# A change to a kernel

A Trainium2 kernel in Tile. Each change is traced through the code before it is run; then its result is given, and at the end why.

## The inputs

From the reference program:

~~~python
D_MODEL = 1024
BATCH = 1
SEQ = 128
DEPTH = 2
DEC_BATCH = 1
DEC_SEQ = 512
PAST_LEN = 128
GRID_W = 64
HEAD_DIM = 64
A_HEADS = 8
A_KV = 2
WINDOW = 128
B_HEADS = 4
B_DIM = 128
C_HEADS = 4
C_DK = 128
C_DV = 128
D_HEADS = 8
D_KV = 2
D_FF = 2816
Q_BLOCK = 128
MLSTM_CHUNK = 64
HGRN_CHUNK = 32
ROPE_THETA = 10000.0
N_EVEN = (DEPTH + 1) // 2
N_ODD = DEPTH // 2
ALPHA = (2 * DEPTH) ** 0.25
BETA = (8 * DEPTH) ** -0.25
EVEN_SIZES = (A_HEADS * HEAD_DIM, A_KV * HEAD_DIM, A_KV * HEAD_DIM,
              B_HEADS * B_DIM, B_HEADS * B_DIM, B_HEADS * B_DIM, 4 * B_HEADS, B_HEADS * B_DIM)
ODD_SIZES = (C_HEADS * C_DK, C_HEADS * C_DK, C_HEADS * C_DK, C_HEADS * C_DV, C_HEADS * C_DV,
             D_HEADS * HEAD_DIM, D_KV * HEAD_DIM, D_KV * HEAD_DIM)
EVEN_OUT = A_HEADS * HEAD_DIM + B_HEADS * B_DIM
ODD_OUT = C_HEADS * C_DV + D_HEADS * HEAD_DIM
NEG_INF = -1e30
F32 = jnp.float32
kernel_name = 'hybrid_diffusion_prefix_step'
~~~

The reference program's inputs, by name, type and shape:

~~~text
x_prompt: float32 [1, 128, 1024]
x_sample: float32 [1, 512, 1024]
c: float32 [1, 1024]
cache_a_k: float32 [1, 1, 128, 2, 64]
cache_a_v: float32 [1, 1, 128, 2, 64]
state_b_C: float32 [1, 1, 2, 4, 128, 128]
state_b_n: float32 [1, 1, 2, 4, 128]
state_b_m: float32 [1, 1, 2, 4]
state_c_S: float32 [1, 1, 2, 4, 128, 128]
cache_d_k: float32 [1, 1, 128, 2, 64]
cache_d_v: float32 [1, 1, 128, 2, 64]
c_ctx: float32 [1024]
ada_w: float32 [2, 1024, 9216]
ada_b: float32 [2, 9216]
ln_g: float32 [2, 3, 1024]
ln_b: float32 [2, 3, 1024]
ffn_w1: float32 [2, 2, 1024, 2816]
ffn_w3: float32 [2, 2, 1024, 2816]
ffn_w2: float32 [2, 2, 2816, 1024]
w_in_even: float32 [1, 1024, 2832]
w_out_even: float32 [1, 1024, 1024]
a_sink: float32 [1, 2, 4]
b_gate_bias: float32 [1, 4, 4]
b_norm_g: float32 [1, 4, 128]
w_in_odd: float32 [1, 1024, 3328]
w_out_odd: float32 [1, 1024, 1024]
c_lb_logits: float32 [2, 512]
c_norm_g: float32 [1, 4, 128]
d_q_norm: float32 [1, 64]
d_k_norm: float32 [1, 64]
~~~

## The kernel

This version passes the check below. Parts that the changes do not touch are left out, as marked.

~~~python
from contextlib import ExitStack
from itertools import islice
import numpy as np
import concourse.bass as bass
import concourse.tile as tile
from concourse import mybir
F32 = mybir.dt.float32
F32R = mybir.dt.float32r
I32 = mybir.dt.int32
U8 = mybir.dt.uint8
AF = mybir.ActivationFunctionType
ALU = mybir.AluOpType
AX = mybir.AxisListType
PSUM = bass.MemoryType.PSUM
P = 128
D = 1024
KD = 8
NS = 512
NT = 640
HALVES = ((0, 384), (384, 640))
HMAX = 384
CHUNKS = ((0, 1, 2), (3, 4))
SEGS = (((0, 384, 1),), ((384, 512, 1), (512, 640, 0)))
NF = 22
DEPTH = 2
ALPHA = (2 * DEPTH) ** 0.25
PIECES = (5, 5, 5, 4, 3)
NEG = -1e30
HD = 64
QSCALE = 0.125
BSCALE = 128.0 ** -0.5
class Arena:
    def __init__(self, t):
        self.t, self.pos = t, 0
    def take(self, n):
        self.pos += n
        return self.t[:, self.pos - n:self.pos]
class Net:
    def __init__(self, ctx, tc, ins, outs):
        self.tc, self.nc, self.i, self.o = tc, tc.nc, ins, outs
        pool = lambda n, b, **k: ctx.enter_context(tc.tile_pool(name=n, bufs=b, **k))
# ... lines 42 to 57 left out
    XN, HN = KD * NT + 16, 2 * KD * NT
    def new_x(self, load):
        t = self.xpool.tile([P, self.XN], F32, tag="x", name="x")
        self.x = t[:, :KD * NT].rearrange("p (k t) -> p k t", k=KD)
        if load:
            for a, b in HALVES:
                for k in range(KD):
                    self.nc.sync.dma_start(out=self.x[:, k, a:b], in_=self.xd[k, :, a:b])
    def new_h(self):
        h = self.hpool.tile([P, 2, KD, NT], F32R, tag="h", name="h")
        self.hh, self.hl = h[:, 0], h[:, 1]
    VN, YN, FN = 2048, 1284, 384
    def vt(self, shape, dtype=F32, name="v"):
        return self.cut(self.vp.tile([P, self.VN], dtype, tag="v", name=name), shape)
    def yt(self, shape, dtype=F32, name="y"):
        return self.cut(self.yp.tile([P, self.YN], dtype, tag="y", name=name), shape)
    def pair(self, name, v=False):
        t = (self.vt if v else self.yt)((2, NT), F32R, name)
        return t[:, 0], t[:, 1]
    def ft(self, n=384, name="f"):
        return self.fp.tile([P, self.FN], F32, tag="f", name=name)[:, :n]
    def sm(self, n, tag, bufs=4):
        return self.small.tile([P, n], F32, tag=tag, name=tag, bufs=bufs)
    @staticmethod
    def cut(t, shape):
        n = int(np.prod(shape))
        letters = "abcd"[:len(shape)]
        pat = f"p ({' '.join(letters)}) -> p {' '.join(letters)}"
        return t[:, :n].rearrange(pat, **dict(zip(letters, shape)))
    def bank(self, tag, name="ps"):
        return self.psum.tile([P, 512], F32, tag=tag, name=name)
    def pm(self, name="pm"):
        return self.bank("m", name)
    def act(self, out, in_, func=AF.Copy, **k):
        return self.nc.scalar.activation(out=out, in_=in_, func=func, **k)
    def tt(self, out, in0, in1, op):
        return self.nc.vector.tensor_tensor(out=out, in0=in0, in1=in1, op=op)
    def ts(self, out, in0, s1, op0, s2=None, op1=None):
        k = {} if op1 is None else {"op1": op1}
        return self.nc.vector.tensor_scalar(out=out, in0=in0, scalar1=s1, scalar2=s2, op0=op0, **k)
    def stt(self, out, in0, s, in1, op0, op1):
        return self.nc.vector.scalar_tensor_tensor(out=out, in0=in0, scalar=s, in1=in1, op0=op0, op1=op1)
    def mm(self, out, lhsT, rhs, start=True, stop=True):
        return self.nc.tensor.matmul(out=out, lhsT=lhsT, rhs=rhs, start=start, stop=stop)
    def tr(self, out, in_):
        self.nc.tensor.transpose(out, in_, self.ident[:in_.shape[0], :in_.shape[0]])
    def split(self, hi, lo, x):
        self.act(hi, x)
        self.tt(lo, x, hi.bitcast(F32), ALU.subtract)
    def spread_rows(self, out, cols):
        for n, c in enumerate(cols):
            self.mm(out, c.to_broadcast([P, out.shape[0]]), self.identr, n == 0, n == 1)
    def mm3(self, out, terms):
        n = len(terms)
        for i, (wh, wl, ah, al) in enumerate(terms):
            self.mm(out, wh, ah, i == 0, False)
            self.mm(out, wh, al, False, False)
            self.mm(out, wl, ah, False, i == n - 1)
    def unit(self, srcs, shape, pool=None):
        nc = self.nc
        raw = self.rawp.tile([P, 1024], F32, tag="raw", name="raw")
        letters = "abc"[:len(shape)]
        pat = f"p ({' '.join(letters)}) -> p {' '.join(letters)}"
        view = lambda t: t.rearrange(pat, **dict(zip(letters, shape)))
        for sel, src in srcs:
            nc.sync.dma_start(out=view(raw)[sel], in_=src)
        w = (self.vp.tile([P, 2, 1024], F32R, tag="v", name="wv") if pool == "v" else
             self.wp.tile([P, 2, 1024], F32R, tag="w", name="w"))
        self.split(w[:, 0], w[:, 1], raw)
        return view(w[:, 0]), view(w[:, 1])
    def col_unit(self, src, c0, pool=None):
        al = slice(None)
        return self.unit([(al, src[:, c0:c0 + P].rearrange("(k p) c -> p k c", p=P))], (KD, P), pool)
    def row_unit(self, src, pool=None):
        return self.unit([(slice(None), src)], (D,), pool)
    def pair_units(self, src, c0, c1):
        al = slice(None)
        return [self.unit([((al, al, j), src[q * 512:(q + 1) * 512, c:c + P].rearrange("(k p) c -> p k c", p=P))
                           for j, c in enumerate((c0, c1))], (4, 2, P)) for q in range(2)]
    def fill(self, n):
        self.due += n
        while self.due >= 1:
            self.due -= 1
            if self.filler is not None and next(self.filler, None) is None:
                self.filler = None
    def step(self, n=1):
        for _ in range(n):
            if self.pend is not None and next(self.pend, None) is None:
                self.pend = None
    def setup(self):
        nc, i = self.nc, self.i
        c = self.const
        self.ident = c.tile([P, P], F32, name="ident")
        nc.sync.dma_start(out=self.ident, in_=i["c_ident"])
        self.ones = c.tile([P, 1], F32, name="ones")
        nc.vector.memset(self.ones, 1.0)
        self.fold = c.tile([P, 32], F32, name="fold")
        nc.vector.tensor_reduce(out=self.fold, in_=self.ident.rearrange("p (a b) -> p b a", b=32), axis=AX.X, op=ALU.add)
        self.mean_w = c.tile([P, 1], F32, name="mean_w")
        nc.vector.memset(self.mean_w, 1.0 / D)
        self.identr = c.tile([P, P], F32R, name="identr")
        self.act(self.identr, self.ident)
        self.mhalf = c.tile([P, 8], F32, name="mhalf")
# ... lines 161 to 174 left out
        self.vec = c.tile([P, 272], F32, name="vec")
        self.stage = self.yp.tile([P, self.YN], F32, tag="y", name="vstage")
# ... lines 177 to 191 left out
        self.sc = c.tile([P, 16], F32, name="sc")
        self.act(self.sc, self.vec[:, 0:16], AF.Silu)
    def vectors(self, b):
        ps = self.pm()
        c = slice(b * P, (b + 1) * P)
        self.tr(ps[:, :P], self.stage[:, c])
        a, e = self.vused[b:b + 2]
        self.nc.vector.tensor_copy(out=self.vec[:, a:e], in_=ps[:, :e - a])
    def v(self, name, o, n):
        a = self.voff[name] + o
        return self.vec[:, a:a + n]
    def load_x(self, hf, tiles):
        nc = self.nc
        for t in tiles:
            src = self.i["x_sample"][0, t * P:(t + 1) * P] if t < 4 else self.i["x_prompt"][0]
            raw = self.yp.tile([P, self.YN], F32, tag="y", name="rawx")[:, :1024]
# ... lines 208 to 215 left out
    def start(self, out):
# ... lines 217 to 221 left out
        b1 = self.small.tile([P, 2, KD], F32, tag="b1", name="b1", bufs=1)
        ab = self.v("ada_b0", 0, 16).rearrange("p (a m) -> p a m", a=2)
# ... lines 224 to 265 left out
    def ada_step(self, acc, rows, k):
        for c, t in enumerate(acc):
            sc = self.sc[:, 8 * c + k:8 * c + k + 1]
            if k == 0:
                self.ts(t, rows, sc, ALU.mult)
            else:
                self.stt(t, rows, sc, t, ALU.mult, ALU.add)
    def ada(self, out, l, s, parts):
        nc = self.nc
        np_ = len(parts)
        sums = self.small.tile([P, 3, 2, 32], F32, tag="sums", name="sums", bufs=1)
        for part in parts:
            for h in range(2):
                c0 = (3 * s + part) * D + h * 512
                acc = self.modp.tile([P, 1024], F32, tag="acc", name="acc", bufs=1)
                for k2 in range(4):
                    raw = self.rawp.tile([P, 1024], F32, tag="raw", name="rawa")
# ... lines 283 to 288 left out
                tr = self.rawp.tile([P, 1024], F32, tag="raw", name="acct")
# ... lines 290 to 306 left out
    def affine(self, mod, g, b):
        gb = self.modp.tile([P, 2, 2, KD], F32, tag="gb", name="gb")
        br = lambda a: a[:, None, :].to_broadcast([P, 2, KD])
        self.tt(gb[:, 0], mod[:, 1], br(g), ALU.mult)
        self.tt(gb[:, 1], mod[:, 1], br(b), ALU.mult)
        self.tt(gb[:, 1], gb[:, 1], mod[:, 0], ALU.add)
        a = self.modp.tile([P, 2, KD], F32, tag="agb", name="agb")
        self.ts(a[:, 0], g, ALPHA, ALU.mult)
        self.ts(a[:, 1], b, ALPHA, ALU.mult)
        return gb, a
    def spread(self, hf, k, xn, sc, bi):
        a, b = HALVES[hf]
        h = self.ft(b - a, "h")
        for s, e, c in SEGS[hf]:
            self.act(h[:, s - a:e - a], xn[:, s - a:e - a], AF.Identity, scale=sc[:, c, k:k + 1], bias=bi[:, c, k:k + 1])
        self.split(self.hh[:, k, a:b], self.hl[:, k, a:b], h)
# ... lines 323 to 345 left out
    def norm(self, hf, sums, gb, agb, spill):
# ... lines 347 to 352 left out
        hl = self.small.tile([P, 2, 2, 4], F32R, tag="rnp", name="rnp")
# ... lines 354 to 371 left out
    def norm_out(self, hf, sums, rows):
# ... lines 373 to 375 left out
        for n, t in enumerate(CHUNKS[hf]):
            yo = self.rawp.tile([P, 1024], F32, tag="raw", name="yo")
# ... lines 378 to 388 left out
    def out_half(self, *a):
        gen = self.out_steps(*a)
        while True:
            try:
                next(gen)
            except StopIteration as e:
                return e.value
# ... lines 396 to 419 left out
    def ffn_units(self, l, j, f, v):
        return [self.col_unit(self.i[n][l, j], f * P, "v" if v else None) for n in ("ffn_w1", "ffn_w3")]
# ... lines 422 to 439 left out
        def load(f):
            if f < NF and f not in units:
                v = f == NF - 1 or not first and (f == 0 or f == 1 and j == 1)
                units[f] = self.ffn_units(l, j, f, v)
# ... lines 444 to 480 left out
    def proj(self, *a):
        for _ in self.proj_steps(*a):
            pass
    def proj_steps(self, w, c0, evac, pool=None):
        wh, wl = self.col_unit(w, c0, pool)
        for hf, (a, b) in enumerate(HALVES):
            p = self.bank("a1", "pj")
            self.mm3(p[:, :b - a], [(wh[:, k], wl[:, k], self.hh[:, k, a:b], self.hl[:, k, a:b]) for k in range(KD)])
            evac(hf, p[:, :b - a])
            yield
# ... lines 491 to 504 left out
    def proj_pair(self, w, c0, c1, evac):
        us = self.pair_units(w, c0, c1)
        for t in range(5):
            p = self.bank("a1", "pn")
            o = p[:, :256]
            c = slice(t * P, (t + 1) * P)
            for k in range(KD):
                wh, wl = (u[:, k % 4].rearrange("p a b -> p (a b)") for u in us[k // 4])
                self.mm(o, self.hh[:, k, c], wh, k == 0, False)
                self.mm(o, self.hl[:, k, c], wh, False, False)
                self.mm(o, self.hh[:, k, c], wl, False, k == KD - 1)
            evac(t, o.rearrange("p (a b) -> p a b", a=2))
            yield
    def rope(self, out, src, o0, n):
        cs = self.cossin
        t1, t2 = self.ft(n, "t1"), self.ft(n, "t2")
        self.nc.vector.stream_shuffle(out=t2, in_=src, mask=[(j + 16) % 32 for j in range(32)])
        self.tt(t1, src, cs[:, 0, o0:o0 + n], ALU.mult)
        self.nc.gpsimd.tensor_tensor(out=t2, in0=t2, in1=cs[:, 1, o0:o0 + n], op=ALU.mult)
        self.nc.gpsimd.tensor_tensor(out=out, in0=t1, in1=t2, op=ALU.add)
    def att_keys(self, kk, kT, g):
        p0, o0 = 64 * g, 64 * (1 - g)
        kh, kl = kk[:, 0], kk[:, 1]
        for n in range(2):
            c = slice(384 * n, 384 * n + 384)
            src = kT[n][p0:p0 + 64]
            self.act(kh[p0:p0 + 64, c], src)
            self.act(kh[o0:o0 + 64, c], src)
            self.tt(kl[p0:p0 + 64, c], src, kh[p0:p0 + 64, c].bitcast(F32), ALU.subtract)
            self.tt(kl[o0:o0 + 64, c], src, kh[p0:p0 + 64, c].bitcast(F32), ALU.subtract)
# ... lines 535 to 544 left out
        def put(d, src):
            self.split(vv[d][:, :, 0], vv[d][:, :, 1], src.rearrange("p (g d) -> p g d", g=2))
# ... lines 547 to 558 left out
    def out_rows(self, src, dst):
        ps = self.pm()
        self.tr(ps[:, :P], src)
        st = self.ft(P, "st")
        self.act(st, ps[:, :P])
        self.nc.sync.dma_start(out=dst, in_=st)
    def q_stack(self, st, q):
        for hd in range(2):
            p0, o0 = 64 * hd, 64 * (1 - hd)
            for (a, b), qh in zip(HALVES, q):
                src = qh[p0:p0 + 64]
                self.act(st[p0:p0 + 64, hd, a:b], src, scale=QSCALE)
                self.stt(st[o0:o0 + 64, hd, a:b], src, QSCALE, st[p0:p0 + 64, hd, a:b].bitcast(F32),
                         ALU.mult, ALU.subtract)
    def att_probs(self, q, ks, tiles, masks, nsink, room, out, rs=None):
        nc = self.nc
        mx, nm, su = self.sm(8, "mx"), self.sm(4, "nm"), self.sm(12, "su")
        def scores(o, hd, t0, t1):
            for n, k in enumerate(ks):
                self.mm(o, q[:, hd], k[:, t0 * P:t1 * P], n == 0, n == 1)
        def minus(c):
            if rs is not None:
                self.stt(nm[:, c], mx[:, c], -1.0, rs[:, c], ALU.mult, ALU.mult)
            elif nsink is None:
                self.ts(nm[:, c], mx[:, c], -1.0, ALU.mult)
            else:
                self.stt(nm[:, c], mx[:, c], -1.0, nsink[:, c], ALU.mult, ALU.min)
        scale = lambda hd: 1.0 if rs is None else rs[:, hd:hd + 1]
        two = []
        if len(tiles) == 1:
            p = self.bank("a2", "s1")
            for hd in range(4):
                scores(p[:, hd * P:(hd + 1) * P], hd, tiles[0], tiles[0] + 1)
            nc.vector.tensor_reduce(out=mx[:, 0:4], in_=p.rearrange("p (a b) -> p a b", a=4), op=ALU.max, axis=AX.X)
            minus(slice(0, 4))
            for hd in range(4):
                r = room[hd][0][:, 0:P]
                self.act(r, p[:, hd * P:(hd + 1) * P], AF.Exp, bias=nm[:, hd:hd + 1], scale=scale(hd),
                         accum_out=su[:, hd:hd + 1])
                out.append([r])
            yield
        else:
            for hd in range(4):
                pos, parts, at = 0, [], []
                for r in room[hd]:
# ... lines 604 to 607 left out
                    n = len(parts)
                    p = self.bank(("a2", "b")[n if len(room[hd]) > 1 else hd % 2], "s1")
                    o = 0
                    while o < len(ts):
# ... lines 612 to 627 left out
                for n, (p, r) in enumerate(parts):
                    self.act(r, p, AF.Exp, bias=nm[:, c], scale=scale(hd), accum_out=su[:, 4 * n + hd:4 * n + hd + 1])
                if len(parts) > 1:
                    two.append(hd)
# ... lines 632 to 637 left out
        if nsink is not None:
            self.tt(su[:, 8:12], nm, nsink, ALU.subtract)
            self.act(su[:, 8:12], su[:, 8:12], AF.Exp)
            self.tt(su[:, 0:4], su[:, 0:4], su[:, 8:12], ALU.add)
# ... lines 642 to 675 left out
    def attention(self, kT, vv, queries, spec, yds, room, nsink=None):
        ar = Arena(self.xpool.tile([P, self.XN], F32R, tag="x", name="att"))
        st = ar.take(4 * NT).rearrange("p (a b) -> p a b", a=4)
        kk = ar.take(2 * 768).rearrange("p (a b) -> p a b", a=2)
        pr = self.wp.tile([P, 2, 2, 512], F32R, tag="w", name="pr")
        pr = [(pr[:, n, 0], pr[:, n, 1]) for n in range(2)]
        ks = kk[:, 0], kk[:, 1]
        qs, rq = yield from queries(0)
        for n in range(10):
            g, j = divmod(n, 5)
            if j == 0:
                self.att_keys(kk, kT, g)
                for b in range(2):
                    self.q_stack(st[:, 2 * b:2 * b + 2], qs[b])
            tiles, masks = spec[j]
            probs = []
            yield from self.att_probs(st[:, :, j * P:(j + 1) * P], ks, tiles, masks,
                                      None if nsink is None else nsink[:, 4 * g:4 * g + 4], room, probs,
                                      None if rq is None else rq[:, j])
            if n == 4:
                qs, rq = yield from queries(1)
            self.att_out(g, j, tiles, probs, vv, pr, yds[g])
    def head_out(self, hs, gate, g, yt, scale=1.0):
        nc = self.nc
        rss = []
        for ch in CHUNKS:
# ... lines 702 to 704 left out
            for n, c in enumerate(ch):
                self.act(junk, hs[c], AF.Square, scale=scale, accum_out=ss[:, n:n + 1])
            self.ts(ss[:, :k], ss[:, :k], 1.0 / 128.0, ALU.mult, 1e-6, ALU.add)
            rs = self.sm(4, "hrs")
            nc.gpsimd.tensor_tensor(out=rs[:, :k], in0=ss[:, :k], in1=self.mhalf[:, :k], op=ALU.pow)
            rss.append(rs)
        for (a, b), ch, rs in zip(HALVES, CHUNKS, rss):
            yield
            yn = self.ft(b - a, "yn")
            for n, c in enumerate(ch):
                self.stt(yn[:, n * P:(n + 1) * P], hs[c], rs[:, n:n + 1], gate[:, c], ALU.mult, ALU.mult)
            yield
            ps = self.pm("ho")
            for n in range(len(ch)):
                self.tr(ps[:, n * P:(n + 1) * P], yn[:, n * P:(n + 1) * P])
            y = self.ft(b - a, "yh")
            self.act(y, ps[:, :b - a], scale=g)
            self.split(yt[0][:, a:b], yt[1][:, a:b], y)
    def out_group(self, wo, grp, acts, mod, tail=None):
        ws = [self.row_unit(wo[(4 * grp + f) * P:(4 * grp + f + 1) * P]) for f in range(4)]
        for hf in range(2):
            s = self.out_half(ws, acts, hf, mod, tail is not None, "a1")
            if tail is not None:
                self.step(10)
                tail(hf, s)
    def out_group_steps(self, wo, grp, acts, mod):
        ws = [self.row_unit(wo[(4 * grp + f) * P:(4 * grp + f + 1) * P]) for f in range(4)]
        for hf in range(2):
            yield from self.out_steps(ws, acts, hf, mod, False, "a1")
    def pairs(self, src, vs):
        out = []
        for n, v in enumerate(vs):
            out.append(self.pair("yp", v))
            self.split(*out[-1], src[:, n])
        return out
    @staticmethod
    def weave(*gens):
        gens = list(gens)
        while gens:
            for e in list(gens):
                for _ in range(e[1]):
                    if next(e[0], e) is e:
                        gens.remove(e)
                        break
    def even(self, mod, tail):
        nc, i = self.nc, self.i
        w, wo = i["w_in_even"][0], i["w_out_even"][0]
        mc = Arena(self.fp.tile([P, self.FN], F32, tag="f", name="mc"))
        t = [self.vt((2048,), F32, "rows") for _ in range(2)]
        t = [u[:, n * NT:(n + 1) * NT] for u in t for n in range(3)]
        t.append(self.rawp.tile([P, 1024], F32, tag="raw", name="rows")[:, :NT])
        rows = self.mlstm_rows(mc, t, w)
        gates = next(rows)
        E = Arena(self.wp.tile([P, self.VN], F32, tag="w", name="E"))
        er = [E.take(512) for _ in range(2)]
        self.cossin = E.take(1024).rearrange("p (a b) -> p a b", a=2)
        nc.sync.dma_start(out=self.cossin, in_=i["c_rope"])
        kT = [self.ft(384, "kT") for _ in range(2)]
        vT = [self.ft(b - a, "vT") for a, b in HALVES]
        def ev_rope(dst):
            def f(hf, p):
                n = 384 if hf == 0 else P
                self.rope(dst[hf][:, :n], p[:, :n], HALVES[hf][0], n)
                if hf == 1:
                    self.act(dst[1][:, -P:], p[:, P:2 * P])
            return f
        def head_room(h, vas):
            t = self.vt((2048,), F32, "mi")
            n = max(0, h - 1) * 5 * (P + 1)
            return [t[:, q * NT:(q + 1) * NT] for q in range(3)] + [vas[:, n:n + 5 * (P + 1)]]
# ... lines 775 to 782 left out
        bm = self.modp.tile([P, 1024], F32, tag="acc", name="bm", bufs=1)
        nc.sync.dma_start(out=bm[:, 0:2 * P], in_=i["c_band"].rearrange("p a b -> p (a b)"))
        band = bm[:, 0:2 * P].rearrange("p (a b) -> p a b", a=2)
        nsink = bm[:, 2 * P:2 * P + 8]
        nc.sync.dma_start(out=nsink, in_=i["a_sink"].rearrange("o g h -> o (g h)").to_broadcast([P, 8]))
        self.ts(nsink, nsink, -1.0, ALU.mult)
        yds = [self.yt((2, NT), F32, "yd") for _ in range(2)]
        def queries(g):
            qs = [[self.ft(e - a, "q") for a, e in HALVES] for _ in range(2)]
            for n, q in enumerate(qs):
                yield from self.proj_steps(w, (2 * g + n) * P, ev_rope(q), "v")
            return qs, None
# ... lines 795 to 802 left out
        def projections(room, cols):
            yield from self.mlstm_in(room, cols, w, 0, heads)
            vas = self.vt((2048,), F32, "va")
            for h in range(1, 4):
                room = head_room(h, vas)
                yield from self.mlstm_in(room, self.mlstm_cols(room, h), w, h, heads)
        proj = projections(room, cols[len(ahead):])
        room = [[er[0]], [er[1]], [bm[:, 384:896]], [self.ft(384, "pq"), bm[:, 896:1024]]]
        self.weave((self.attention(kT, vv, queries, spec, yds, room, nsink), 1), (rows, 1),
                   (islice(proj, 5 + 2 * 9), 1))
        st = self.mrows
        yb = []
        def both(ar, h):
            return [(self.mlstm_head(n, heads[n], [ar.take(NT) for _ in range(3)] + [ar.take(NS)], yb, n % 2 == 1, *st), 1)
                    for n in (h, h + 1)]
        ya = self.pairs(yds[0], (False, False)) + self.pairs(yds[1][:, 0:1], (False,))
        ar = Arena(self.xpool.tile([P, self.XN], F32, tag="x", name="xarena"))
# ... lines 820 to 822 left out
        ar = Arena(self.hpool.tile([P, self.HN], F32, tag="h", name="harena"))
        self.weave(*both(ar, 2))
        self.out_group(wo, 0, ya, mod)
        self.new_h()
        self.out_group(wo, 1, yb, mod, tail)
    def mlstm_rows(self, mc, t, w):
        nc, i = self.nc, self.i
        pair = self.pair("ma")
        tmp = Arena(self.ft(384, "mtmp"))
        raw = tmp.take(P).rearrange("p (k c) -> p k c", k=KD)
        nc.sync.dma_start(out=raw, in_=w[:, 2304:2320].rearrange("(k p) c -> p k c", p=P))
        wg = self.wp.tile([P, 2, 1024], F32R, tag="w", name="wg")
        nc.gpsimd.memset(wg.bitcast(F32), 0.0)
        wgv = wg.rearrange("p a (k c) -> p a k c", k=KD)
        sgn = tmp.take(1)
        nc.gpsimd.memset(sgn[0:64], -1.0)
        nc.gpsimd.memset(sgn[64:128], 1.0)
        gbias = tmp.take(1)
        nc.gpsimd.memset(gbias, 0.0)
        m0 = tmp.take(1)[0:64]
        nc.gpsimd.memset(m0, 0.0)
        for q, src in enumerate((0, 2, 1, 3)):
            r = raw[:, :, 4 * src:4 * src + 4]
            self.split(wgv[:, 0, :, 32 * q:32 * q + 4], wgv[:, 1, :, 32 * q:32 * q + 4], r)
            nc.sync.dma_start(out=gbias[32 * q:32 * q + 4], in_=i["b_gate_bias"][0, src].rearrange("(h o) -> h o", o=1))
        for d in range(2):
            nc.sync.dma_start(out=m0[32 * d:32 * d + 4], in_=i["state_b_m"][0, 0, d].rearrange("(h o) -> h o", o=1))
        z, gi, e, u, d, D0 = (a[0:64] for a in t[:6])
        rt = t[6]
        ma = t[0]
        mu = ma[0:64]
        def evac(hf, p):
            a, b = HALVES[hf]
            self.act(gi[:, a:b], p[0:64], AF.Identity, bias=gbias[0:64])
            self.act(z[:, a:b], p[64:128], AF.Identity, bias=gbias[64:128])
        yield (wgv[:, 0], wgv[:, 1]), evac
        self.act(e, z, AF.Abs)
        self.act(e, e, AF.Exp, scale=-1.0)
        self.ts(u, e, 1.0, ALU.add)
        self.ts(d, u, -1.0, ALU.add, 1e-30, ALU.max)
        nc.vector.reciprocal(out=d, in_=d)
        self.tt(e, e, d, ALU.mult)
        self.act(u, u, AF.Ln)
        self.tt(e, e, u, ALU.mult)
        self.stt(z, z, 0.0, e, ALU.min, ALU.subtract)
        yield
        F, B = slice(0, 4), slice(32, 36)
        rmask, bc = u, d
        nc.gpsimd.memset(rmask, 1.0)
        nc.gpsimd.memset(rmask[F, ::P], 0.0)
        nc.gpsimd.memset(rmask[B, P - 1::P], 0.0)
        for t in (bc, D0):
            nc.gpsimd.memset(t, 0.0)
        scan = nc.vector.tensor_tensor_scan
        scan(out=bc[F], data0=rmask[F], data1=z[F], initial=0.0, op0=ALU.mult, op1=ALU.add)
        scan(out=bc[B, ::-1], data0=rmask[B, ::-1], data1=z[B, ::-1], initial=0.0, op0=ALU.mult, op1=ALU.add)
        nc.gpsimd.memset(mu, 0.0)
        self.tt(rt[0:64], gi, bc, ALU.subtract)
        nc.vector.tensor_copy(out=D0[F, P:NS:P], in_=bc[F, P - 1:NS - P:P])
        nc.vector.tensor_copy(out=D0[B, P - 1:NS - P:P], in_=bc[B, P:NS:P])
# ... lines 883 to 885 left out
        scan(out=mu[B, NT - 1:NS - 1:-1], data0=D0[B, NT - 1:NS - 1:-1], data1=rt[B, NT - 1:NS - 1:-1],
             initial=0.0, op0=ALU.add, op1=ALU.max)
        scan(out=mu[B, NS - 1::-1], data0=D0[B, NS - 1::-1], data1=rt[B, NS - 1::-1], initial=m0[B],
             op0=ALU.add, op1=ALU.max)
        yield
        mp = tmp.take(5)[0:64]
        nc.gpsimd.memset(mp, 0.0)
        mn = tmp.take(5)[0:64]
        nc.gpsimd.memset(mn, 0.0)
        self.tt(mn[F], bc[F, P - 1::P], mu[F, P - 1::P], ALU.add)
        self.tt(mn[B], bc[B, ::P], mu[B, ::P], ALU.add)
        nc.vector.tensor_copy(out=mp[F, 0:1], in_=m0[F])
        nc.vector.tensor_copy(out=mp[F, 1:4], in_=mn[F, 0:3])
        nc.vector.tensor_copy(out=mp[B, 3:4], in_=m0[B])
        nc.vector.tensor_copy(out=mp[B, 0:3], in_=mn[B, 1:4])
        c5 = lambda t: t.rearrange("p (c t) -> p c t", c=5)
        self.tt(c5(e), mp[:, :, None].to_broadcast([64, 5, P]), c5(mu), ALU.subtract)
        self.act(ma[64:128], e, AF.Exp)
        self.act(pair[0], ma, scale=sgn)
        self.stt(pair[1], ma, sgn, pair[0].bitcast(F32), ALU.mult, ALU.subtract)
        self.tt(gi, bc, mu, ALU.add)
        self.act(rt[64:128], gi, AF.Exp, scale=-1.0)
        for dr in range(2):
            nc.sync.dma_start(out=self.o["new_state_b_m"][0, 0, dr].rearrange("(h o) -> h o", o=1),
                              in_=mn[32 * dr:32 * dr + 4, 4:5])
        yield
        yield
        col = mc.take(80).rearrange("p (c q) -> p c q", c=5)
        for hf, ch in enumerate(CHUNKS):
            ps = self.pm()
            for n, c in enumerate(ch):
                self.tr(ps[:, n * P:(n + 1) * P], rt[:, c * P:(c + 1) * P])
            pv = ps[:, :len(ch) * P].rearrange("p (c q r) -> p c q r", q=4, r=32)
            for n, c in enumerate(ch):
                self.act(col[:, c].rearrange("p (q r) -> p q r", q=4), pv[:, n, :, 0:4])
        tri = mc.take(2 * P).rearrange("p (a b) -> p a b", a=2)
        nc.sync.dma_start(out=tri, in_=i["c_tri"])
        self.mrows = pair, col, tri
    def mlstm_cols(self, ar, h):
        sl = lambda t, hf: t[:, HALVES[hf][0]:HALVES[hf][1]]
        return [(768 + h * P, lambda hf, p: self.act(sl(ar[0], hf), p)),
                (1280 + h * P, lambda hf, p: self.act(sl(ar[1], hf), p, scale=BSCALE))]
    def mlstm_in(self, ar, cols, w, h, heads):
        nc = self.nc
        qT, kT = ar[0:2]
        so, va = (t.rearrange("p (c t) -> p c t", c=5) for t in ar[2:4])
        for col in cols:
            yield from self.proj_steps(w, *col)
        def ev(t, p):
            self.act(va[:, t, 0:P], p[:, 0])
            self.act(so[:, t], p[:, 1], AF.Tanh, scale=0.5)
        nc.gpsimd.memset(va[:, :, P:P + 1], 1.0)
        heads.append((qT, kT, va, so))
        yield from self.proj_pair(w, 1792 + h * P, 2320 + h * P, ev)
        nc.gpsimd.tensor_scalar(out=ar[2], in0=ar[2], scalar1=0.5, scalar2=0.5, op0=ALU.mult, op1=ALU.add)
    def mlstm_head(self, h, ins, temps, yb, in_v, ma, col, tri):
        nc, i = self.nc, self.i
        qT, kT, va, so = ins
        c5 = lambda t: t.rearrange("p (c t) -> p c t", c=5)
        kn, hs, W = c5(temps[0]), c5(kT), temps[1:3]
        qps = (temps[3], qT)
        for hf, ch in enumerate(CHUNKS):
            ps = self.pm()
            for n, c in enumerate(ch):
                self.tr(ps[:, n * P:(n + 1) * P], kT[:, c * P:(c + 1) * P])
            self.act(kn[:, ch[0]:ch[-1] + 1], ps[:, :len(ch) * P].rearrange("p (c t) -> p c t", t=P))
        ws = self.sm(10, "ws", 2).rearrange("p (a b) -> p a b", a=2)
        for hf, ch in enumerate(CHUNKS):
            a, b = HALVES[hf]
            kq = self.bank("a2", "kq")
            for n, c in enumerate(ch):
                cc = slice(c * P, (c + 1) * P)
                self.mm(kq[:, n * P:(n + 1) * P], kT[:, cc], qT[:, cc])
            for dr in range(2):
                r = 32 * dr + h
                nmu = self.bank("b", "nmu")
                for q in range(2):
                    self.mm(nmu[:, :b - a], self.identr[0:64, r:r + 1].to_broadcast([64, P]), ma[q][0:64, a:b], q == 0, q == 1)
                for n, c in enumerate(ch):
                    self.stt(W[dr][:, c * P:(c + 1) * P], nmu[:, n * P:(n + 1) * P], col[:, c, 4 * dr + h:4 * dr + h + 1],
                             tri[:, dr], ALU.add, ALU.min)
                self.act(W[dr][:, a:b], W[dr][:, a:b], AF.Exp)
                last = P - 1 if dr == 0 else 0
                nc.vector.tensor_copy(out=ws[:, dr, ch[0]:ch[-1] + 1],
                                      in_=W[dr][:, a:b].rearrange("p (c t) -> p c t", t=P)[:, :, last])
                self.tt(W[dr][:, a:b], W[dr][:, a:b], kq[:, :b - a], ALU.mult)
            yield
        dec = self.sm(8, "dec").rearrange("p (a b) -> p a b", a=2)
        for dr in range(2):
            r = 32 * dr + h
            last = P - 1 if dr == 0 else 0
            for hf in range(2):
                a, b = (0, 384) if hf == 0 else (384, 512)
                ab = self.pm("ab")
                for q in range(2):
                    self.mm(ab[:, :b - a], self.identr[64:128, 64 + r:64 + r + 1].to_broadcast([64, P]),
                            ma[q][64:128, a:b], q == 0, q == 1)
                self.tt(qps[dr][:, a:b], qT[:, a:b], ab[:, :b - a], ALU.mult)
                nc.vector.tensor_copy(out=dec[:, dr, a // P:b // P],
                                      in_=ab[:, :b - a].rearrange("p (c t) -> p c t", t=P)[:, :, last])
        two = lambda name: self.ft(2 * P + 4, name).rearrange("p (a b) -> p a b", a=2)
        C = two("C")
        for dr in range(2):
            nc.sync.dma_start(out=C[:, dr, 0:P], in_=i["state_b_C"][0, 0, dr, h])
            nc.sync.dma_start(out=C[:, dr, P:P + 1], in_=i["state_b_n"][0, 0, dr, h].rearrange("(p o) -> p o", o=1))
        em = col.rearrange("p c q -> p (c q)")
        for n in range(5):
            cs = (n, 3 - n) if n < 4 else (4, 4)
            num = self.bank("b", "num")[:, :2 * P + 2].rearrange("p (a b) -> p a b", a=2)
            for dr, c in enumerate(cs):
                cc = slice(c * P, (c + 1) * P)
                self.mm(num[:, dr], W[dr][:, cc], va[:, c, 0:P + 1], True, c == 4)
                if c < 4:
                    self.mm(num[:, dr], qps[dr][:, cc], C[:, dr, 0:P + 1], False, True)
            e0, e1 = (16 * c + 8 + 4 * dr + h for dr, c in enumerate(cs))
# ... lines 1001 to 1004 left out
            for dr, c in enumerate(cs):
                if n < 2 or n == 4 and dr == 0:
                    self.act(hs[:, c], num[:, dr, 0:P], scale=den[:, 2 + dr:3 + dr])
                else:
                    self.stt(hs[:, c], num[:, dr, 0:P], den[:, 2 + dr:3 + dr], hs[:, c], ALU.mult, ALU.add)
            if n != 3:
                kw = two("kw")
                dC = self.pm("dC")[:, :2 * P + 2].rearrange("p (a b) -> p a b", a=2)
                for dr, c in enumerate(cs):
                    self.act(kw[:, dr, 0:P], kn[:, c], scale=ws[:, dr, c:c + 1])
                    self.mm(dC[:, dr], kw[:, dr, 0:P], va[:, c, 0:P + 1])
                C2 = two("C2")
                if n < 4:
                    for dr, c in enumerate(cs):
                        self.stt(C2[:, dr, 0:P + 1], C[:, dr, 0:P + 1], dec[:, dr, c:c + 1], dC[:, dr], ALU.mult, ALU.add)
                    C = C2
                else:
# ... lines 1022 to 1026 left out
            yield
        yb.append(self.pair("yb", in_v))
        yt = yb[-1]
        yield from self.head_out([hs[:, c] for c in range(5)], so, self.v("b_norm_g", h, 1), yt)
    def odd(self, mod, tail):
# ... lines 1032 to 1034 left out
        E = Arena(self.wp.tile([P, self.VN], F32, tag="w", name="E"))
        er = [E.take(256) for _ in range(4)]
        self.cossin = E.take(1024).rearrange("p (a b) -> p a b", a=2)
        nc.sync.dma_start(out=self.cossin, in_=i["c_rope"])
        Z = Arena(self.modp.tile([P, 1024], F32, tag="acc", name="oc", bufs=1))
        hsel, bsel, gq, room5 = Z.take(2), Z.take(P)[0:2], Z.take(2), Z.take(NT)
        nc.sync.dma_start(out=hsel, in_=i["c_hsel"])
        nc.sync.dma_start(out=bsel, in_=i["c_bsel"])
# ... lines 1043 to 1047 left out
        def normed(c0, dst, which, pool=None):
            segs = (((0, 384, 0),), ((0, P, 0), (P, 2 * P, dst[1].shape[-1] - P)))
            def ev(hf, p):
# ... lines 1051 to 1061 left out
                self.ts(rs[:, :nch], pv[:, 0:nch], 1e-6, ALU.add)
                nc.gpsimd.tensor_tensor(out=rp[:, :nch], in0=rs[:, :nch], in1=self.mhalf[:, 0:nch], op=ALU.pow)
                def rest():
                    pt = self.bank("a2", "qrt")
# ... lines 1066 to 1071 left out
                    for s, e, o in segs[hf]:
                        d = dst[hf][:, o:o + e - s]
                        self.stt(d, d, gq[:, which:which + 1], pb[:, s:e], ALU.mult, ALU.mult)
                    n = 384 if hf == 0 else P
                    self.rope(dst[hf][:, :n], dst[hf][:, :n], a, n)
                return rest
            return self.col_unit(w, c0, pool), ev
        def query(c0, dst, rq, b):
            def ev(hf, p):
                a, ch = HALVES[hf][0], CHUNKS[hf]
                nch = 2 * len(ch)
                self.act(dst[hf], p, scale=gq[:, 0:1])
                sq = self.ft(HALVES[hf][1] - a, "qsq")
                self.act(sq, p, AF.Square)
# ... lines 1086 to 1090 left out
                two = lambda t: t[:, :nch].rearrange("p (c h) -> p c h", h=2)
                nc.gpsimd.tensor_tensor(out=rq[:, ch[0]:ch[-1] + 1, 2 * b:2 * b + 2], in0=two(rs), in1=two(self.mhalf), op=ALU.pow)
                n = 384 if hf == 0 else P
                self.rope(dst[hf][:, :n], dst[hf][:, :n], a, n)
            return self.col_unit(w, c0, "v"), ev
        new_rq = lambda: self.small.tile([P, 20], F32, tag="rq", name="rq", bufs=2).rearrange("p (c h) -> p c h", c=5)
# ... lines 1097 to 1107 left out
        def queries(g):
            qs, rq = ([], new_rq()) if g else ([q0], rq0)
            while len(qs) < 2:
                q = [self.ft(e - a, "q") for a, e in HALVES]
                (wh, wl), ev = query(2560 + (2 * g + len(qs)) * P, q, rq, len(qs))
                qs.append(q)
                for hf, (a, b) in enumerate(HALVES):
                    p = self.bank(("a1", "b")[hf], "pj")
                    self.mm3(p[:, :b - a], [(wh[:, k], wl[:, k], self.hh[:, k, a:b], self.hl[:, k, a:b]) for k in range(KD)])
                    ev(hf, p[:, :b - a])
                    yield
            return qs, rq
        spec = [([0, 1, 2, 3, 4], None)] * 4 + [([5], None)]
        heads = []
        def projections(room, cols):
            yield from self.hgrn_in(room, cols, w, 0, heads)
            left = []
            for h in range(1, 4):
                t = [self.vt((3, NT), F32, "hi") for _ in range(1 if len(left) == 2 else 2)]
                if not left:
                    room, left = [t[0][:, 2], t[0][:, 0:2], t[1][:, 0], t[1][:, 1]], [t[1][:, 2]]
                elif len(left) == 1:
                    room, left = [left[0], t[0][:, 0:2], t[0][:, 2], t[1][:, 0]], [t[1][:, 1:3], None]
                else:
                    room = [t[0][:, 0], left[0], t[0][:, 1], t[0][:, 2]]
                yield from self.hgrn_in(room, self.hgrn_cols(room, h, lb), w, h, heads)
        proj = projections(room, cols[len(ahead):])
        room = [[self.ft(384, "pq"), r] for r in er]
        lmask = self.fp.tile([P, 4 * self.FN], U8, tag="f", name="lmask")[:, :160].rearrange("p (a b) -> p a b", a=5)
        wide = self.rawp.tile([P, 1024], I32, tag="raw", name="wide")[:, :160].rearrange("p (a b) -> p a b", a=5)
        nc.sync.dma_start(out=wide, in_=i["c_lmask"])
        nc.gpsimd.tensor_copy(out=lmask, in_=wide)
        self.weave((self.attention(kT, vv, queries, spec, yds, room), 1), (islice(proj, 2 * 2 + 5), 1))
        yc = []
        def head(ar, n):
            return self.hgrn_head(n, heads[n], [ar.take(4 * NT)] + [ar.take(NT) for _ in range(2)], yc, lmask, n == 3), 1
        yd = self.pairs(yds[0], (False, False)) + self.pairs(yds[1][:, 0:1], (False,))
        xt = self.xpool.tile([P, self.XN], F32, tag="x", name="xarena")
# ... lines 1146 to 1149 left out
        self.weave(head(Arena(self.hpool.tile([P, self.HN], F32, tag="h", name="harena")), 3),
# ... lines 1151 to 1153 left out
    def lower_bound(self):
# ... lines 1155 to 1158 left out
        self.tt(m, lg[:, 0], lg[:, 1], ALU.max)
        self.tt(e, lg, m[:, None, :].to_broadcast([P, 2, 4]), ALU.subtract)
        self.act(e, e, AF.Exp)
        lb = self.sm(8, "lb").rearrange("p (l h) -> p l h", l=2)
# ... lines 1163 to 1168 left out
    def hgrn_cols(self, room, h, lb):
        qT, f = room[0:2]
        f1, f0 = f[:, 0], f[:, 1]
        def evq(hf, p):
            a, b = HALVES[hf]
            self.act(qT[:, a:b], p, AF.Tanh, scale=0.5)
            self.stt(qT[:, a:b], qT[:, a:b], 1.0, p, ALU.add, ALU.mult)
        def evf(f):
            def ev(hf, p):
                a, b = HALVES[hf]
                self.act(f[:, a:b], p, AF.Tanh, scale=0.5)
                self.ts(f[:, a:b], f[:, a:b], lb[:, 1, h:h + 1], ALU.mult, lb[:, 0, h:h + 1], ALU.add)
            return ev
        return [(h * P, evq), (512 + h * P, evf(f1)), (1024 + h * P, evf(f0))]
    def hgrn_in(self, room, cols, w, h, heads):
        qT, f = room[0:2]
        v, gt = (r.rearrange("p (c t) -> p c t", c=5) for r in room[2:4])
        for n, col in enumerate(cols):
            yield from self.proj_steps(w, *col, "v" if h == 0 and n < 2 else None)
        def evv(t, p):
            self.act(v[:, t], p[:, 0])
            self.act(gt[:, t], p[:, 1], AF.Tanh, scale=0.5)
            self.stt(gt[:, t], gt[:, t], 1.0, p[:, 1], ALU.add, ALU.mult)
        heads.append((qT, f, v, gt))
        yield from self.proj_pair(w, 1536 + h * P, 2048 + h * P, evv)
    def hgrn_head(self, h, ins, temps, yc, lmask, in_v):
        nc, i = self.nc, self.i
        qT, ft, v, gt = ins
        qk = temps[0].rearrange("p (d t) -> p d t", d=4)
        base = qk[:, 0, 0:1]
        Q, K = (qk[:, 1], qk[:, 2]), (qk[:, 3], qk[:, 0])
        S, kcs = qT, temps[1:3]
        ff = ft.rearrange("p d t -> p (d t)")
        view = lambda t, off, *ap: bass.AP(tensor=t.tensor, offset=t.offset + off, ap=[t.ap[0]] + [list(a) for a in ap])
        self.act(qk[:, 0::3], ft, AF.Identity, scale=-1.0, bias=1.0)
        self.tt(view(base, 2 * NT, (-NT, 2), (1, NT)), ft, qT[:, None, :].to_broadcast([P, 2, NT]), ALU.mult)
        kc = kcs[1]
        self.tt(kc, K[0], K[1], ALU.add)
        D = self.ft(160, "diag").rearrange("p (c t) -> p c t", c=5)
# ... lines 1208 to 1212 left out
        for lev in range(7):
# ... lines 1214 to 1242 left out
            if lev < 5:
                nc.vector.copy_predicated(out=D, mask=lmask[:, lev, None, :].to_broadcast([P, 5, 32]), data=ps)
            tot = ff[:, :4 * nb].rearrange("p (n two) -> p n two", two=2)
            self.tt(ff[:, :2 * nb], tot[:, :, 0], tot[:, :, 1], ALU.mult)
# ... lines 1247 to 1293 left out
    def run(self, upto=6):
        nc = self.nc
        subs = [(l, s) for l in range(DEPTH) for s in range(3)][:upto]
        mods = [self.modp.tile([P, 3, 2, KD], F32, tag=f"mod{n}", name=f"mod{n}", bufs=1) for n in range(len(subs))]
# ... lines 1298 to 1302 left out
        def modulations(now, lst):
            for n, parts in lst:
                if n < len(subs):
                    self.gate = n == now
                    yield from self.ada(mods[n], *subs[n], parts)
                    self.gate = False
        fillers = {0: [(0, (2,)), (1, (0, 1, 2)), (2, (0, 1))], 2: [(2, (2,)), (3, (0, 1, 2))],
                   3: [(4, (0, 1, 2)), (5, (0, 1))], 5: [(5, (2,))]}
        for n, (l, s) in enumerate(subs):
# ... lines 1312 to 1316 left out
            def tail(hf, sums):
                if hf == 0:
                    if last:
                        self.nxt = self.wp.tile([P, 2, 1024], F32, tag="w", name="yg")
                        for q, name in enumerate(("ln_g", "ln_b")):
                            nc.sync.dma_start(out=self.nxt[:, q], in_=self.i[name][l, s:s + 1].to_broadcast([P, D]))
                    else:
                        self.nxt = self.affine(mods[n + 1], g, b)
                self.pend = self.norm_out(hf, sums, self.nxt) if last else self.norm(hf, sums, *self.nxt, s == 0)
                self.step()
# ... lines 1327 to 1345 left out
    tri = np.stack([np.where(a <= b, 0.0, NEG), np.where(a >= b, 0.0, NEG)], 1).astype(f)
# ... lines 1347 to 1351 left out
_INS = ["x_prompt", "x_sample", "c", "cache_a_k", "cache_a_v", "state_b_C", "state_b_n", "state_b_m", "state_c_S",
# ... lines 1353 to 1355 left out
_OUTS = [("y_prompt", (1, 128, 1024)), ("y_sample", (1, 512, 1024)), ("new_cache_a_k", (1, 1, 128, 2, 64)),
# ... lines 1357 to 1360 left out
def kernel(**inputs):
# ... lines 1362 to 1364 left out
    arrays, ins, outs = {}, {}, {}
    feed = {n: np.ascontiguousarray(inputs[n]) for n in _INS}
    feed.update(consts())
    for name, a in feed.items():
        arrays[f"in_{name}"] = a
        ins[name] = nc.dram_tensor(f"in_{name}", a.shape, mybir.dt.from_np(a.dtype), kind="ExternalInput").ap()
    for name, shape in _OUTS:
        outs[name] = nc.dram_tensor(f"out_{name}", shape, F32, kind="ExternalOutput").ap()
# ... lines 1373 to 1378 left out
~~~

## The check

Each version is built for the chip and then run in the instruction-level simulator with its race detector on. The run must end, and the outputs must be finite and agree with the reference within bounds. A version can fail by a data race, a semaphore race, a deadlock, NaN or inf, wrong values, a read of memory that it has not written, or a refusal by the build. The simulator fills memory that was never written with NaN and refuses most reads of bytes that still belong to an earlier tile. Tile gives a tile its slot at its first write; tiles of one tag take their slots in the order in which the code first writes them, while other ready work may be reordered; a deadlock over slots is found when the kernel is built. The race detector takes semaphore waits and drains, with what follows from them, as order. Queue order serves between TensorE's matmuls and transposes, except in the row-tile case below; on another engine it does not order a compute instruction's write after an earlier compute instruction's read, whatever the distance. It also counts as data races, when nothing orders them, two engines on one PSUM bank and 32-partition quadrant, reads included; two matmuls from different row tiles of one tiling mode into one bank and quadrant; and two Pool instructions in which different Q7 cores both read or both write the same 16 partitions, the cores being counted from each operand's start partition. A wait on an engine's compute instruction covers its earlier compute instructions. Most reads of SBUF or PSUM bytes last written under another tensor's name are refused, padding included.

## Change 1, to the kernel above

~~~diff
--- before.py
+++ after.py
@@ -849,8 +849,15 @@
             nc.sync.dma_start(out=m0[32 * d:32 * d + 4], in_=i["state_b_m"][0, 0, d].rearrange("(h o) -> h o", o=1))
         z, gi, e, u, d, D0 = (a[0:64] for a in t[:6])
         rt = t[6]
-        ma = t[0]
+        ma, m3 = t[0], t[3]
         mu = ma[0:64]
+        s1, s2 = tmp.take(1), tmp.take(1)
+        nc.gpsimd.memset(s1, -1.0)
+        nc.gpsimd.memset(s2, 1.0)
+        for q in range(4):
+            nc.gpsimd.memset(s1[32 * q:32 * q + 16], 1.0)
+            nc.gpsimd.memset(s2[32 * q:32 * q + 16], 0.0)
+        self.tt(s2, s2, sgn, ALU.mult)
         def evac(hf, p):
             a, b = HALVES[hf]
             self.act(gi[:, a:b], p[0:64], AF.Identity, bias=gbias[0:64])
@@ -901,8 +908,14 @@
         c5 = lambda t: t.rearrange("p (c t) -> p c t", c=5)
         self.tt(c5(e), mp[:, :, None].to_broadcast([64, 5, P]), c5(mu), ALU.subtract)
         self.act(ma[64:128], e, AF.Exp)
+        for q in range(4):
+            nc.sync.dma_start(out=ma[32 * q + 16:32 * q + 20], in_=ma[32 * q:32 * q + 4])
         self.act(pair[0], ma, scale=sgn)
-        self.stt(pair[1], ma, sgn, pair[0].bitcast(F32), ALU.mult, ALU.subtract)
+        self.act(m3, ma, scale=s2)
+        self.stt(pair[1], pair[0].bitcast(F32), s1, m3, ALU.mult, ALU.add)
+        sel = pair[0][:, 0:16]
+        quarter = self.identr.bitcast(F32).rearrange("p (q r) -> p q r", q=4)
+        self.tt(sel.rearrange("p (q r) -> p q r", q=4), quarter[:, :, 0:4], quarter[:, :, 16:20], ALU.add)
         self.tt(gi, bc, mu, ALU.add)
         self.act(rt[64:128], gi, AF.Exp, scale=-1.0)
         for dr in range(2):
@@ -920,7 +933,7 @@
                 self.act(col[:, c].rearrange("p (q r) -> p q r", q=4), pv[:, n, :, 0:4])
         tri = mc.take(2 * P).rearrange("p (a b) -> p a b", a=2)
         nc.sync.dma_start(out=tri, in_=i["c_tri"])
-        self.mrows = pair, col, tri
+        self.mrows = pair[1], sel, col, tri
     def mlstm_cols(self, ar, h):
         sl = lambda t, hf: t[:, HALVES[hf][0]:HALVES[hf][1]]
         return [(768 + h * P, lambda hf, p: self.act(sl(ar[0], hf), p)),
@@ -938,7 +951,7 @@
         heads.append((qT, kT, va, so))
         yield from self.proj_pair(w, 1792 + h * P, 2320 + h * P, ev)
         nc.gpsimd.tensor_scalar(out=ar[2], in0=ar[2], scalar1=0.5, scalar2=0.5, op0=ALU.mult, op1=ALU.add)
-    def mlstm_head(self, h, ins, temps, yb, in_v, ma, col, tri):
+    def mlstm_head(self, h, ins, temps, yb, in_v, ma, sel, col, tri):
         nc, i = self.nc, self.i
         qT, kT, va, so = ins
         c5 = lambda t: t.rearrange("p (c t) -> p c t", c=5)
@@ -957,10 +970,8 @@
                 cc = slice(c * P, (c + 1) * P)
                 self.mm(kq[:, n * P:(n + 1) * P], kT[:, cc], qT[:, cc])
             for dr in range(2):
-                r = 32 * dr + h
                 nmu = self.bank("b", "nmu")
-                for q in range(2):
-                    self.mm(nmu[:, :b - a], self.identr[0:64, r:r + 1].to_broadcast([64, P]), ma[q][0:64, a:b], q == 0, q == 1)
+                self.mm(nmu[:, :b - a], sel[:, 4 * dr + h:4 * dr + h + 1].to_broadcast([P, P]), ma[:, a:b])
                 for n, c in enumerate(ch):
                     self.stt(W[dr][:, c * P:(c + 1) * P], nmu[:, n * P:(n + 1) * P], col[:, c, 4 * dr + h:4 * dr + h + 1],
                              tri[:, dr], ALU.add, ALU.min)
@@ -972,14 +983,11 @@
             yield
         dec = self.sm(8, "dec").rearrange("p (a b) -> p a b", a=2)
         for dr in range(2):
-            r = 32 * dr + h
             last = P - 1 if dr == 0 else 0
             for hf in range(2):
                 a, b = (0, 384) if hf == 0 else (384, 512)
                 ab = self.pm("ab")
-                for q in range(2):
-                    self.mm(ab[:, :b - a], self.identr[64:128, 64 + r:64 + r + 1].to_broadcast([64, P]),
-                            ma[q][64:128, a:b], q == 0, q == 1)
+                self.mm(ab[:, :b - a], sel[:, 8 + 4 * dr + h:9 + 4 * dr + h].to_broadcast([P, P]), ma[:, a:b])
                 self.tt(qps[dr][:, a:b], qT[:, a:b], ab[:, :b - a], ALU.mult)
                 nc.vector.tensor_copy(out=dec[:, dr, a // P:b // P],
                                       in_=ab[:, :b - a].rearrange("p (c t) -> p c t", t=P)[:, :, last])
~~~

### Trace

1. Hunks in order.
   - Hunk 1 (`mlstm_rows`, set-up): names `m3 = t[3]`, takes two more columns `s1`, `s2` of `tmp`, adds ten Pool memsets and one Vector multiply.
   - Hunk 2: four DMAs copy rows of `ma` inside `ma`; a second `act` writes `m3`; a new `stt` writes `pair[1]`; `sel` is written over `pair[0][:, 0:16]`.
   - Hunk 3: `self.mrows` becomes four items.
   - Hunk 4: `mlstm_head` takes `sel` as well.
   - Hunks 5 and 6: the two-matmul groups into `nmu` (tag `b`) and `ab` (tag `m`) become one matmul each with K = 128.

2. Space and names. `tmp` is `self.ft(384, "mtmp")`. The takes are 128 + 1 + 1 + 1 = 131, then `s1`, `s2` = 133, then `mp` and `mn` = 143. This is below 384. `m3 = t[3]` is bound before `for t in (bc, D0):` rebinds `t`, so `m3` is the full 128-partition view whose first 64 rows are `u`.

3. Pool memsets. `s1` is filled over 128 partitions, then `s1[32 * q:32 * q + 16]` for starts 0, 32, 64, 96. For q = 1, the core counted from start 32 is core 0, while the full memset gives partitions 32 to 47 to core 2. Can that be a Pool race? The Trainium skill says that consecutive Pool instructions are no barrier between Q7 cores, so a semaphore wait is needed. The writes are to the same bytes through one tile, so Tile sees a write after a write. The untouched lines `nc.gpsimd.memset(rmask, 1.0)` then `nc.gpsimd.memset(rmask[B, P - 1::P], 0.0)` have the same shape: core 2 then core 0 on partitions 32 to 35, same bytes, with no other engine between. Since that version passes the race detector, Tile puts the needed wait for such an overlap. `s1`, `s2` and `sgn` use separate columns.

4. `self.tt(s2, s2, sgn, ALU.mult)`. Both inputs start at partition 0 in SBUF and are fully written: `sgn` by its two 64-row memsets, `s2` by five. Result: rows with r mod 32 below 16 hold 0; rows 16 to 31 of each group hold -1 for partitions below 64 and +1 above. The in-place single column is elementwise, and Tile orders Vector after Pool.

5. Is all of `ma` written before it is read over 128 rows? `nc.gpsimd.memset(mu, 0.0)` covers rows 0 to 63 over all 640 columns, then scans rewrite rows 0 to 3 and 32 to 35. `self.act(ma[64:128], e, AF.Exp)` covers the rest; `e` comes from `mp` (zeroed) and `mu`, so unused rows give exp(0) = 1. No NaN fill remains.

6. DMAs. q = 0: rows 16 to 19 take rows 0 to 3; q = 1: 48 to 51 from 32 to 35; q = 3: 112 to 115 from 96 to 99. Source and destination are disjoint in every DMA and across them. The copies start at odd partitions such as 16, which a DMA may address. They carry fp32 to fp32, no cast, so the sync queue suits. The readers of `ma` afterwards are in the same tile, so Tile makes them wait on all four.

7. Who reads the altered rows of `mu`? `self.tt(gi, bc, mu, ALU.add)` comes after the DMAs. Rows 16 to 19 and 48 to 51 of `gi` are now 0 plus a copy of `mu`, where they were 0 before. Then `rt[64:128]` has exp(-mu) in rows 80 to 83 and 112 to 115. These go through `self.tr(... rt ...)`. Can exp(-mu) overflow? The main rows hold exp(-(bc + mu)) with `bc` a sum of log-sigmoids, at most 0, so exp(-mu) is no larger than a value already present. It stays finite. `col` reads only `pv[:, n, :, 0:4]`, that is rows 32q to 32q+3, so the altered rows are not used. `mn`, `mp` and `c5(e)` are computed earlier than the DMAs.

8. `m3`. `self.act(m3, ma, scale=s2)` overwrites rows 0 to 63, formerly `rmask`. The last readers of `rmask` are the two `bc` scans, earlier, and Tile holds the write after them. Rows 64 to 127 of `t[3]` were never written, but this `act` writes all 128 before the `stt` reads. The form with a [P, 1] scale is that of the line above it.

9. Arithmetic. `pair[0]` = round(sgn·ma), the high part. The `stt` gives pair[0]·s1 + m3. Row 0: hi·1 + 0 = hi. Row 16: hi·(-1) + (-1)·ma[16], and ma[16] = ma[0], so this is the remainder lo. Row 64: +hi; row 80: ma - hi = lo. So `pair[1]` holds hi in rows 32q+j and lo in rows 32q+16+j, rounded on write as F32R; hi is already representable. Rows outside are finite.

10. `sel`. It overwrites columns 0 to 15 of `pair[0]` after the `stt` reads them; both run on Vector in one tile, and Tile tracks this write after read. Is anything else of `pair[0]` read later? The new `mrows` carries only `pair[1]` and `sel`, so no. Views: `quarter[:, q, 0:4]` is identity columns 32q to 32q+3, `quarter[:, q, 16:20]` is 32q+16 to 32q+19. The sum puts 1 at rows 32q+j and 32q+16+j of column 4q+j. Shapes are [128, 4, 4] on all three operands, and the output dtype is F32R, as the matmul expects.

11. Heads. `nmu` for dr = 1, h = 2 takes column 6: q = 1, j = 2, rows 34 and 50. The old row was 32 + 2 = 34. For dr = 0, h = 0 column 0 gives rows 0 and 16. `ab` for dr = 1, h = 3 takes 8 + 4 + 3 = 15: q = 3, rows 99 and 115; the old row was 64 + 35 = 99. Each sums hi + lo over K = 128, with zero weights on finite rows. The result matches the old two-step sum.

12. PSUM. The default `start=True, stop=True` opens and closes each group in one instruction, so bits are cleared and data overwritten. Columns are at most 384, inside a 512-column bank. Output covers 128 partitions as before. Removed matmuls carried no hand-written waits, and the 64-row tiles at rows 0 and 64 are gone, which lowers row-tile exposure.

13. Arguments and lifetimes. `both` ends its call with `*st`; four items meet `ma, sel, col, tri`. `pair` still takes its `y` slot at `self.act(pair[0], ma, scale=sgn)`, and the second `rows` tile still lives until `gi = bc + mu` reads `bc`, so no slot order or lifetime grows. Some lines of `even` and `mlstm_rows` are left out; printed uses of `mrows` all agree.

14. Weighing. No fault was found. The riskiest new access is the Pool overlap on `s1`/`s2`, closed by the identical `rmask[B, P - 1::P]` overlap, and next the changed `mu` rows, closed by `pv[:, n, :, 0:4]` and the bound on exp(-mu). The forecast is that the version passes.

Verdict before the run: it passes the check (chance of passing: 86 in 100).

### Result

The version passed the check.

## Why change 1 passed

A near version was refused by the build:

~~~text
ValueError: only gpsimd can initiate dmas that cast (dtypes that differ, or float32r to float32r), but attempted to cast in_=AP(tensor=Tile(name='ma_5014', shape=VecI64([128, 1284]), dtype=dt.float32r, base_partition=0, manual_sbuf_range=None, manual_base_name=None, donated_from=None), offset=640, ap=[[1284, 4], [1, 640]], const_val=None, runtime_checks=(), dep_tracking_offset=None) to out=AP(tensor=Tile(name='ma_5014', shape=VecI64([128, 1284]), dtype=dt.float32r, base_partition=0, manual_sbuf_range=None, manual_base_name=None, donated_from=None), offset=20544, ap=[[1284, 4], [1, 640]], const_val=None, runtime_checks=(), dep_tracking_offset=None)
[cut]
~~~

From that version to this one (the hunks that bear on the fault; 3 others are left out):

~~~diff
--- before.py
+++ after.py
@@ -850,6 +850,13 @@
         z, gi, e, u, d, D0 = (a[0:64] for a in t[:6])
         rt = t[6]
-        ma = t[0]
+        ma, m3 = t[0], t[3]
         mu = ma[0:64]
+        s1, s2 = tmp.take(1), tmp.take(1)
+        nc.gpsimd.memset(s1, -1.0)
+        nc.gpsimd.memset(s2, 1.0)
+        for q in range(4):
+            nc.gpsimd.memset(s1[32 * q:32 * q + 16], 1.0)
+            nc.gpsimd.memset(s2[32 * q:32 * q + 16], 0.0)
+        self.tt(s2, s2, sgn, ALU.mult)
         def evac(hf, p):
             a, b = HALVES[hf]
@@ -902,10 +909,12 @@
         self.tt(c5(e), mp[:, :, None].to_broadcast([64, 5, P]), c5(mu), ALU.subtract)
         self.act(ma[64:128], e, AF.Exp)
+        for q in range(4):
+            nc.sync.dma_start(out=ma[32 * q + 16:32 * q + 20], in_=ma[32 * q:32 * q + 4])
         self.act(pair[0], ma, scale=sgn)
-        self.stt(pair[1], ma, sgn, pair[0].bitcast(F32), ALU.mult, ALU.subtract)
-        for q in range(4):
-            nc.sync.dma_start(out=pair[0][32 * q + 16:32 * q + 20], in_=pair[1][32 * q:32 * q + 4])
-        sel = mc.take(112).bitcast(F32R)
-        self.tt(sel, self.identr[:, 0:112].bitcast(F32), self.identr[:, 16:128].bitcast(F32), ALU.add)
+        self.act(m3, ma, scale=s2)
+        self.stt(pair[1], pair[0].bitcast(F32), s1, m3, ALU.mult, ALU.add)
+        sel = pair[0][:, 0:16]
+        quarter = self.identr.bitcast(F32).rearrange("p (q r) -> p q r", q=4)
+        self.tt(sel.rearrange("p (q r) -> p q r", q=4), quarter[:, :, 0:4], quarter[:, :, 16:20], ALU.add)
         self.tt(gi, bc, mu, ALU.add)
         self.act(rt[64:128], gi, AF.Exp, scale=-1.0)
~~~

The place most easily broken is the move of the low parts into rows 32q+16 to 32q+19, since rows cross partitions there by a DMA. The near version issued `nc.sync.dma_start(out=pair[0][32 * q + 16:32 * q + 20], in_=pair[1][32 * q:32 * q + 4])`, where both sides are tile `ma_5014` of dtype float32r. The message refuses exactly this: "only gpsimd can initiate dmas that cast (dtypes that differ, or float32r to float32r)". Its offsets fit q = 0: 20544 = 16 · 1284, and 640 is the second half of the pair. The Trainium skill's DMA page agrees: a float32r source is read as float32, so a float32r destination always casts, and casting is SWDGE only.

This version copies before the split: `out=ma[32 * q + 16:32 * q + 20], in_=ma[32 * q:32 * q + 4]`, with `ma = t[0]` cut from an F32 tile, so nothing casts. The split is then rebuilt in place: `s1` is 1 on rows 0 to 15 of each group of 32 and -1 elsewhere, `s2` is 0 and `sgn` there. So `self.stt(pair[1], pair[0].bitcast(F32), s1, m3, ALU.mult, ALU.add)` leaves the high part in rows 32q+j and the remainder in 32q+16+j. `sel` has ones at both rows, so one matmul sums them.

On a chip. No chip run of this version is shown, and a pass in the simulator leaves that open.

The trace in hindsight. The forecast was right. Step 6 decided it ("fp32 to fp32, no cast"), with steps 9 and 10 for the values. Step 1's count of ten Pool memsets holds (2 + 4 · 2 = 10), and step 3's "with no other engine between" fits the printed `rmask` lines. That Tile puts a wait there is inferred from the earlier version's pass, and this pass bears it out for the simulator only. In step 6 "odd partitions such as 16" is loose wording: 16 is even, and what is meant is a start that is not a multiple of 32. Step 7's bound on exp(-mu) is sound: `bc` is a sum of values `min(z, 0)` minus a non-negative term. Step 13 rested partly on left-out lines of `even` and `mlstm_rows`.

To carry over. When rows are moved between partitions by a DMA on the sync queue, check the dtype of both tiles: float32r to float32r counts as a cast and only GpSimd may issue it, so copy the F32 data before the split.
